# A change to a kernel

A Trainium2 kernel in raw Bass for eight cores. Each change is traced through the code before it is run; then its result is given, and at the end why.

## The inputs

From the reference program:

~~~python
D_MODEL = 1024
BATCH = 1
SEQ = 1024
DEPTH = 1
CHUNK = 64
Q_BLOCK = 128
HEAD_DIM = D_MODEL // 16
N_HEADS_DIFF = D_MODEL // 256
N_HEADS_SB = D_MODEL // 128
DIFF_QK_WIDTH = N_HEADS_DIFF * 2 * HEAD_DIM
DIFF_V_WIDTH = N_HEADS_DIFF * 2 * HEAD_DIM
SB_WIDTH = N_HEADS_SB * HEAD_DIM
N_BRANCHES = 2
IN_WIDTH = 2 * DIFF_QK_WIDTH + DIFF_V_WIDTH + 3 * SB_WIDTH + N_BRANCHES * D_MODEL
D_FF = ((8 * D_MODEL // 3 + 255) // 256) * 256
CONV_WIDTH = 3
N_BUCKETS = 32
MAX_DISTANCE = 128
NORM_EPS = 1e-6
kernel_name = "hybrid_diff_stickbreak_convffn_block"
_drawn_inputs = setup_inputs
def setup_inputs(seed: int = 0) -> dict:
    key = jax.random.key(seed)
    ks = jax.random.split(key, 20)
    f32 = jnp.float32
    nrm = lambda k, shape, s: jax.random.normal(k, shape, f32) * s
    return {
        "x": nrm(ks[0], (BATCH, SEQ, D_MODEL), 1.0),
        "norm_mix_g": 1.0 + nrm(ks[1], (DEPTH, D_MODEL), 0.02),
        "w_in": nrm(ks[2], (DEPTH, D_MODEL, IN_WIDTH), D_MODEL ** -0.5),
        "diff_lambda_q1": nrm(ks[3], (DEPTH, HEAD_DIM), 0.1),
        "diff_lambda_k1": nrm(ks[4], (DEPTH, HEAD_DIM), 0.1),
        "diff_lambda_q2": nrm(ks[5], (DEPTH, HEAD_DIM), 0.1),
        "diff_lambda_k2": nrm(ks[6], (DEPTH, HEAD_DIM), 0.1),
        "diff_subln_g": 1.0 + nrm(ks[7], (DEPTH, 2 * HEAD_DIM), 0.02),
        "rel_bias": nrm(ks[8], (N_BUCKETS, N_HEADS_DIFF), 0.5),
        "w_branch_diff": nrm(ks[9], (DEPTH, DIFF_V_WIDTH, D_MODEL), DIFF_V_WIDTH ** -0.5),
        "w_branch_sb": nrm(ks[10], (DEPTH, SB_WIDTH, D_MODEL), SB_WIDTH ** -0.5),
        "w_out": nrm(ks[11], (DEPTH, D_MODEL, D_MODEL), D_MODEL ** -0.5),
        "norm_ffn_g": 1.0 + nrm(ks[12], (DEPTH, D_MODEL), 0.02),
        "w_ffn_up": nrm(ks[13], (DEPTH, D_MODEL, 2 * D_FF), D_MODEL ** -0.5),
        "ffn_conv_w": nrm(ks[14], (DEPTH, CONV_WIDTH, D_FF), CONV_WIDTH ** -0.5),
        "ffn_conv_b": nrm(ks[15], (DEPTH, D_FF), 0.02),
        "w_ffn_down": nrm(ks[16], (DEPTH, D_FF, D_MODEL), D_FF ** -0.5),
        "norm_final_g": 1.0 + nrm(ks[17], (D_MODEL,), 0.02),
    }
def setup_inputs(seed=0):
    import zlib
    import numpy as np
    out = dict(_drawn_inputs(seed))
    spreads = {}
    factors = {'norm_mix_g': 2.876,
     'diff_lambda_q1': 4.769,
     'diff_lambda_k1': 3.463,
     'diff_lambda_q2': 8.0,
     'diff_subln_g': 6.245,
     'norm_ffn_g': 4.03,
     'ffn_conv_b': 5.586,
     'norm_final_g': 2.871}
    for name, (base, spread) in spreads.items():
        noise = np.random.default_rng([zlib.crc32(name.encode()), seed]).standard_normal(out[name].shape)
        drawn = base * np.exp(spread * noise) if base else spread * noise
        out[name] = __import__('jax').numpy.asarray(drawn.astype(out[name].dtype))
    for name, factor in factors.items():
        out[name] = (out[name] * factor).astype(out[name].dtype)
    return out
~~~

## The kernel

This version passes the check below. Parts that the changes do not touch are left out, as marked.

~~~python
from contextlib import ExitStack
import numpy as np
import concourse.bass as bass
from concourse import mybir
CORES = 8
P = 128
D = 1024
S = 1024
KT = D // P
HD = D // 16
OWN = S // CORES
HALO = 2
Q = OWN + HALO
Q0 = S - Q
MAP = 32
HROWS = MAP + 2 * HALO
NH = 4
NPAIR = 4
CHUNK = 64
D_FF = ((8 * D // 3 + 255) // 256) * 256
NF = D_FF // P
NB = 32
WIN = 2 * P
EPS = 1e-6
LAMBDA_INIT = 0.2
SCALE = HD ** -0.5
NEG = -1e30
dt = mybir.dt
f32, f32r = dt.float32, dt.float32r
ACT = mybir.ActivationFunctionType
ALU = mybir.AluOpType
AX = mybir.AxisListType
PACK = [("sb_mask", 2 * Q), ("pad", KT), ("real", KT), ("keep", 1), ("g_ffn", KT), ("g_sub", 1),
        ("conv_w", 3 * NF), ("conv_b", NF), ("far", NH), ("far_h", 2)]
DQ, DK, DV, SQ, SK, SV, GATE = 0, 512, 1024, 1536, 2048, 2560, 3072
HELD = 5
DOWN_LAG = 3
B_GROUP = 4
B_GROUPS = [(g, min(B_GROUP, NF - g)) for g in range(0, NF, B_GROUP)]
B_LATE = 2
def weight_slots():
    s = []
    def k_blocks(fam, a, b):
        s.extend([("K", fam, i) for i in range(a, b)])
    def v_halves(fam, u):
        s.extend([("V", fam, u, h) for h in range(2)])
    def one(*slot):
        s.append(slot)
# ... lines 49 to 81 left out
SLOTS = weight_slots()
NS = len(SLOTS)
FIRST_OUT = SLOTS.index(("out", 0))
FIRST_HELD = SLOTS.index(("gate", 2 * KT - HELD))
LAST_VALUE = SLOTS.index(("V", "s", 1, 1))
RAW_A, RAW_B, PAIRS = 4, 12, 3
SHARED = LAST_VALUE + 1
WARM_UP = 18
EARLY = 4
SPLIT = [n for n, s in enumerate(SLOTS) if s[0] in ("K", "V", "b", "down")]
FFN_SPLIT = SPLIT.index(LAST_VALUE) + 1
def pair_places():
    at, before, last = [], [], {}
    for i in range(len(SPLIT)):
        at.append(i % PAIRS if i < FFN_SPLIT else (i - FFN_SPLIT) % (PAIRS + B_LATE))
        before.append(last.get(at[i]))
        last[at[i]] = i
    return at, before
PAIR_AT, PAIR_BEFORE = pair_places()
def raw_places():
    at, fills, last, out = [], {}, {}, []
    for n in range(NS):
        turn = (n - SHARED) % (RAW_A + RAW_B)
        at.append(n % RAW_A if n < SHARED else (SHARED + turn) % RAW_A if turn < RAW_A else turn)
    for n, b in enumerate(at):
        out.append((b, fills.get(b, 0), last.get(b)))
        fills[b] = fills.get(b, 0) + 1
        last[b] = n
    return out
RAW_AT = raw_places()
def build(nc, t, out):
    ctx = ExitStack()
    def sem(name):
        return ctx.enter_context(nc.semaphore(name))
    def sbuf(stack, name, shape, dtype=f32):
        return stack.enter_context(nc.sbuf_tensor(name, shape, dtype))
    with ctx:
        PS = ctx.enter_context(nc.psum_tensor("PS", [P, 8, 512], f32))
        RA = sbuf(ctx, "RA", [P, RAW_A, 1024])
        WA = sbuf(ctx, "WA", [P, PAIRS, 2, 1024], f32r)
# ... lines 122 to 140 left out
        RBQ = sbuf(ctx, "RBQ", [P, Q])
# ... lines 142 to 152 left out
        QF = sbuf(ctx, "QF", [P, 2, Q])
        XO = sbuf(ctx, "XO", [P, KT, Q])
        HQ = sbuf(ctx, "HQ", [P, KT, Q])
        Y = sbuf(ctx, "Y", [P, NH + NPAIR, Q])
        one = ExitStack()
        HT = sbuf(one, "HT", [P, 2, KT, S], f32r)
        two = ExitStack()
        KB = [sbuf(two, f"K{i}", [P, 2, S], f32r) for i in range(4)]
        four = ExitStack()
        VS = [sbuf(four, f"VS{i}", [P, KT, NPAIR // 2, 2 * P], f32r) for i in range(2)]
        four.close()
        VB = []
# ... lines 165 to 168 left out
        QD = sbuf(three, "QD", [P, NH, 2, Q], f32r)
        QZ = sbuf(three, "QZ", [P, 2, NH, HROWS], f32r)
        BT = sbuf(three, "BT", [P, NH, WIN])
        BTH = sbuf(three, "BTH", [HROWS, 2, WIN])
        RB = sbuf(three, "RB", [P, S])
        PR = sbuf(three, "PR", [P, 2, S])
        AT = sbuf(three, "AT", [P, KT, Q])
        DG = AT[:, :, 0:P]
        HS = sbuf(three, "HS", [P, KT, 2 * HALO])
        HA = sbuf(three, "HA", [P, KT, 2 * HALO])
        three.close()
        three = ExitStack()
        QB = sbuf(three, "QB", [P, NPAIR, 2, 2 * Q], f32r)
        ZC = sbuf(three, "ZC", [P, 4, 2 * Q])
        AB = sbuf(three, "AB", [P, 2, 2 * Q])
        WF = sbuf(three, "WF", [P, 3, 2 * Q])
        WX = sbuf(three, "WX", [P, 3, 2, 2 * Q], f32r)
        YT = sbuf(three, "YT", [P, 2, Q])
        SPR = sbuf(three, "SPR", [P, 4, 2, 2 * Q], f32r)
        SU = sbuf(three, "SU", [P, 2, NH * Q])
# ... lines 189 to 191 left out
        XT = sbuf(two, "XT", [P, KT, S])
        SQX = sbuf(two, "SQX", [P, 3, S])
# ... lines 194 to 199 left out
        MM = sbuf(two, "MM", [P, KT, Q])
# ... lines 201 to 203 left out
        RS = sbuf(two, "RS", [P, 2, Q])
        junk = sbuf(two, "junk", [P, 512])
        XR = sbuf(two, "XR", [P, D])
        ZR = sbuf(two, "ZR", [P, D])
        ZG = X1S.rearrange("p k q -> p (k q)")[:, 0:512]
        GF = sbuf(two, "GF", [P, D])
        FA = sbuf(two, "FA", [P, 2, Q])
        FC = sbuf(two, "FC", [P, 2, OWN])
        BR = sbuf(two, "BR", [P, 2, B_GROUP * P])
        HX = sbuf(two, "HX", [P, 2, KT, OWN], f32r)
        rst = sbuf(two, "rst", [P, 1])
        WL = sbuf(two, "WL", [P, B_LATE, 2, 1024], f32r)
        FP = sbuf(two, "FP", [P, 2, OWN])
        GH = sbuf(two, "GH", [P, 4, 2, OWN], f32r)
# ... lines 218 to 220 left out
        RBW = sbuf(one, "RBW", [P, RAW_B, 1024])
        GD = sbuf(one, "GD", [P, KT, Q])
        GS = sbuf(one, "GS", [P, KT, Q])
        TD = sbuf(one, "TD", [P, KT, Q])
# ... lines 225 to 254 left out
        b_ar, b_wh, b_we, b_wl = sem("b_arg"), sem("b_weight_hi"), sem("b_weight"), sem("b_weight_lo")
        v_hi, b_y1, b_y2 = sem("pr_values_hi"), sem("b_y_crossed"), sem("b_y_added")
        b_av, b_y = sem("b_av"), sem("b_y")
        m_sg, m_td0 = sem("m_sigmoid"), sem("m_diff_gated")
        m_mm, m_g, m_m = sem("m_products"), sem("m_gated"), sem("m_merged")
# ... lines 260 to 274 left out
        def raw(n):
            b = RAW_AT[n][0]
            return RA[:, b, :] if b < RAW_A else RBW[:, b - RAW_A, :]
        def pair(n):
            b = PAIR_AT[SPLIT.index(n)]
            return WA[:, b] if b < PAIRS else WL[:, b - PAIRS]
        def w_loaded(n):
            return raw_ld[RAW_AT[n][0]], 16 * (RAW_AT[n][1] + 1)
# ... lines 283 to 294 left out
        def split_done(n):
            return (e_lo, n + 3) if n < 2 else (w_lo, SPLIT.index(n) - 1)
        def raw_free(n):
            return split_done(n) if n in SPLIT else multiplied(n)
        def wait_weights(pe, n):
            if n in SPLIT:
                pe.wait_ge(*split_done(n))
            else:
                pe.wait_ge(*w_loaded(n))
        def w_view(n, k):
            if n in SPLIT:
                return pair(n).rearrange("p h (k c) -> p h k c", k=k)
            return raw(n).rearrange("p (k c) -> p k c", k=k)
# ... lines 308 to 330 left out
        NG = len(groups)
        LAST_KV = max(g for g in range(NG) if groups[g][0] in "KV") + 1
        OUT_BANK = [4, 5, 6, 7, 0, 1, 2, 3]
        def read(g):
            values = groups[g][0] == "V"
            return p_evv if values else p_evd, sum(1 for e in groups[:g + 1] if (e[0] == "V") == values)
        def wait_bank(pe, g):
            before = [e for e in range(g) if groups[e][4] == groups[g][4]]
            if before:
                pe.wait_ge(*read(before[-1]))
        def last_group(*key):
            return max(g for g in range(NG) if groups[g][:len(key)] == key)
# ... lines 343 to 345 left out
        def read_late():
            steps.extend([("ev", g) for g in late])
            late.clear()
        def split_to(end):
            ahead = SPLIT[split_at[0]:end]
            split_at[0] = max(split_at[0], end)
            return [("hi", m) for m in ahead], [("lo", m) for m in ahead]
# ... lines 353 to 385 left out
        def diff_pair(u):
            i = 3 * u
            return [[("score", i, 0)], [], [("turn", i)], [("score", i + 1, 0), ("score", i + 1, 1)], [], [],
                    [("turn", i + 1)], [], [("av", i + 1)], [("score", i + 2, 0), ("score", i + 2, 1)], [], [],
                    [("turn", i + 2)], [], [("av", i + 2)] + ([("zero_q",)] if u else [])]
        NT = NPAIR * KT
        tiles = [(p, j) for p in range(NPAIR) for j in reversed(range(KT))]
        at = {s: [n for n, x in enumerate(SLOTS[:FIRST_OUT]) if x[:2] == s] for s in
              (("K", "d"), ("V", "d"), ("Q", "d"), ("K", "s"), ("V", "s"), ("Q", "s"))}
        n = 0
        def project_to(end, fill=()):
            nonlocal n
            fill = list(fill)
            while n < end:
                project(n, fill)
                n += 1
            for x in fill:
                steps.extend(x)
# ... lines 404 to 429 left out
        def stream(*more):
            nonlocal n
            steps.append((SLOTS[n][0], n, SLOTS[n][-1]) if SLOTS[n][0] != "gate" else ("mm", n, 0))
            steps.extend(more)
            n += 1
        def stream_halves(*more):
            nonlocal n
            first, count = n, len(more) // 2
            for half in range(2):
                for x in range(count):
                    m = first + x
                    if half == 0:
                        n += 1
                    steps.append((SLOTS[m][0], m, SLOTS[m][-1], half))
                    steps.extend(more[count * half + x])
        def add_steps(b):
            return ([("add_x", b)] if b < KT else []) + ([("norm_x", b - 1)] if b else [])
# ... lines 447 to 492 left out
        def bank(b, w=512):
            return PS[:, b, 0:w]
        def two_banks(b):
            return PS[:, b:b + 2, :].rearrange("p a s -> p (a s)")
        def item(i):
            u, r = divmod(i, 3)
            return (HROWS if r == 0 else P), u, r - 1
        def heads_to(i):
            return 2 * (i // 3) + max(i % 3, 1) - 1
        def halo_cols(c):
            return PS[:, 4:6, 0:4 * HROWS].rearrange("p a (k c) -> p a k c", k=4)[:, :, :, c:c + 2 * HALO]
        def z_read(x):
            def masked(y):
                return tiles[y][1] >= KT - 2
            return b_zm if masked(x) else b_zc, sum(1 for y in range(x + 1) if masked(y) == masked(x))
        def so_banks(i):
            b = (4 + 2 * i) % 8
            return PS[:, b:b + 2, 0:Q]
        def value_his(u, k):
            return VS[u][:, k, :, :].rearrange("p a (r s c) -> p (a r) s c", r=2, s=2)[:, :, 0, :]
        def value_los(u, k):
            return VS[u][:, k, :, :].rearrange("p a (r s c) -> p (a r) s c", r=2, s=2)[:, :, 1, :]
        def sb_view(b):
            return PS[:, b, 0:2 * Q].rearrange("p (h q) -> p h q", h=2)
        with nc.Block() as block:
            @block.sync
            def _(sp):
                def x_load(k):
                    sp.dma_start(XT[:, k, :], t["xt"][k]).then_inc(x_ld[k], 16)
                def w_load(n):
                    if RAW_AT[n][2] is not None:
                        sp.wait_ge(*raw_free(RAW_AT[n][2]))
                    if RAW_AT[n][0] >= RAW_A and RAW_AT[n][1] == 0:
                        sp.wait_ge(p_mm, LAST_KV)
                    sp.dma_start(raw(n), t["weights"][n]).then_inc(w_loaded(n)[0], 16)
                def early_load(n):
                    sp.dma_start(raw(n)[:, 0:EARLY * P], t["weights"][n][:, 0:EARLY * P]).then_inc(e_ld[n], 16)
                def rest_load(n):
                    sp.dma_start(raw(n)[:, EARLY * P:], t["weights"][n][:, EARLY * P:]).then_inc(w_loaded(n)[0], 16)
# ... lines 532 to 565 left out
                def h_piece(k, at):
                    act.activation(HT[:, 0, k, at], XT[:, k, at], ACT.Copy, scale=g_mix[:, k:k + 1]).then_inc(h_hi, 1)
                def early(n):
                    act.wait_ge(e_ld[n], 16)
                    act.activation(pair(n)[:, 0, 0:EARLY * P], raw(n)[:, 0:EARLY * P], ACT.Copy).then_inc(e_hi, 1)
                def rest(n):
                    act.wait_ge(*w_loaded(n))
                    act.activation(pair(n)[:, 0, EARLY * P:], raw(n)[:, EARLY * P:], ACT.Copy).then_inc(e_hi, 1)
                def square(k):
                    if k >= 4:
                        act.wait_ge(s_acc, k - 3)
                    to = SQX[:, k % 3, :] if k else acc[:, :]
                    act.activation(to, XT[:, k, :], ACT.Square).then_inc(s_sq, 1)
                def hi(n):
                    i = SPLIT.index(n)
                    act.wait_ge(*w_loaded(n))
                    if PAIR_BEFORE[i] is not None:
                        act.wait_ge(*multiplied(SPLIT[PAIR_BEFORE[i]]))
                    act.activation(pair(n)[:, 0, :], raw(n), ACT.Copy).then_inc(w_hi, 1)
# ... lines 585 to 603 left out
                def scales():
                    for c in range(2):
                        act.wait_ge(s_bc, c + 1)
                        act.activation(RB[:, c * 512:(c + 1) * 512], bank(4 + c), ACT.Ln, bias=eps[:, 0:1],
                                       scale=1.0 / D).then_inc(s_rt, 1)
                    act.wait_ge(s_rt, 2)
                    act.activation(RB[:, :], RB[:, :], ACT.Exp, scale=-0.5).then_inc(s_rb, 1)
                    act.wait_ge(s_rb, 1)
                    act.activation(RBQ[:, :], RB[:, Q0:S], ACT.Copy).then_inc(s_rb, 1)
                    act.wait_ge(s_lam, 2)
                    act.activation(lam_e[:, :], lam_s[:, :], ACT.Exp).then_inc(s_lame, 1)
# ... lines 615 to 646 left out
                def score(i, n):
                    rows, _, r = item(i)
                    m = 2 * i + n
                    act.wait_ge(d_mx, m + 1)
                    if i:
                        act.wait_ge(d_tr, 2 * i)
                    act.activation(PR[0:rows, n, :], two_banks(4 + 2 * n)[0:rows, :], ACT.Exp,
                                   bias=nmax[0:rows, n:n + 1],
                                   accum_out=esum[0:rows, n:n + 1]).then_inc(d_ex, 1 if r >= 0 else 2)
# ... lines 656 to 670 left out
                def av(i):
                    _, u, r = item(i)
                    h = 2 * u + r
                    act.wait_ge(d_o, h + 1)
                    act.activation(Y[:, h, :], bank(6, Q), ACT.Copy).then_inc(d_y, 1)
                def subln():
                    act.wait_ge(d_y, NH)
                    act.activation(SU[:, 0, :].rearrange("p (h q) -> p h q", h=NH), Y[:, 0:NH, :],
                                   ACT.Square).then_inc(n_sq, 1)
                    act.wait_ge(n_ss, 1)
                    for c in range(2):
                        act.activation(SU[:, 1, c * 2 * Q:(c + 1) * 2 * Q], bank(6 + c, 2 * Q), ACT.Ln,
                                       bias=eps[:, 0:1], scale=1.0 / P).then_inc(n_rt, 1)
                    act.wait_ge(n_rt, 2)
                    act.activation(SU[:, 1, :], SU[:, 1, :], ACT.Exp, scale=-0.5).then_inc(n_rc, 1)
# ... lines 686 to 707 left out
                def sigmoid():
                    act.wait_ge(*read(NG - 1))
                    for gates in (GD, GS):
                        act.activation(gates[:, :, :], gates[:, :, :], ACT.Sigmoid).then_inc(m_sg, 1)
                def norm_x(b):
                    act.wait_ge(o_x, b + 1)
                    act.activation(H2[:, b, :], X1[:, b, :], ACT.Copy, scale=g_ffn[:, b:b + 1]).then_inc(r_h, 1)
                    act.activation(X1S[:, b, :], X1[:, b, :], ACT.Square).then_inc(r_sq, 1)
                    act.activation(HX[:, 0, b, :], X1[:, b, HALO:Q], ACT.Copy,
                                   scale=g_ffn[:, b:b + 1]).then_inc(r_xh, 1)
                def norm2():
                    act.preload_act_table_set("natural_log_exp_and_others")
                    act.wait_ge(r_ss, 1)
                    act.activation(RS[:, 0, :], bank(6, Q), ACT.Ln, bias=eps[:, 0:1], scale=1.0 / D).then_inc(r_rt, 1)
                    act.wait_ge(r_rt, 1)
                    act.activation(RS[:, 1, :], RS[:, 0, :], ACT.Exp, scale=-0.5).then_inc(r_rc, 1)
                def conv(f):
                    act.wait_ge(f_as, f + 1)
                    if f >= 2:
                        act.wait_ge(f_p, f - 1)
                    act.activation(FC[:, f % 2, :], FA[:, f % 2, HALO:Q], ACT.Identity,
                                   scale=conv_w[:, 2, f:f + 1], bias=conv_b[:, f:f + 1]).then_inc(f_c0, 1)
                def gelu(f):
                    c = FC[:, f % 2, :]
                    act.wait_ge(f_c2, f + 1)
                    act.activation(c, c, ACT.Gelu).then_inc(f_g, 1)
                def b_rows(g):
                    act.wait_ge(f_b, sum(B_GROUPS[g]))
                    act.wait_ge(r_rw, 1)
                    if g >= 2:
                        act.wait_ge(f_bt, g - 1)
                    w = B_GROUPS[g][1] * P
                    act.activation(BR[:, g % 2, 0:w], bank(2 * (g % 2) + 1, w), ACT.Copy,
                                   scale=rst[:, 0:1]).then_inc(f_bs, 1)
                def product(f):
                    act.wait_ge(f_p, f + 1)
                    if f >= 4:
                        act.wait_ge(f_dn, f - 3)
                    act.activation(GH[:, f % 4, 0, :], FP[:, f % 2, :], ACT.Copy).then_inc(f_h, 1)
# ... lines 747 to 769 left out
            def _(dve):
                def h_piece(k, at, count):
                    dve.wait_ge(h_hi, count)
                    dve.scalar_tensor_tensor(HT[:, 1, k, at], XT[:, k, at], g_mix[:, k:k + 1],
                                             HT[:, 0, k, at].bitcast(f32), ALU.mult, ALU.subtract).then_inc(h_lo, 1)
                def early(n, at, count):
                    dve.wait_ge(e_hi, count)
                    dve.tensor_tensor(pair(n)[:, 1, at], raw(n)[:, at], pair(n)[:, 0, at].bitcast(f32),
                                      ALU.subtract).then_inc(e_lo, 1)
                def add(k):
                    dve.wait_ge(s_sq, k + 1)
                    if k > 1:
                        dve.wait_ge(s_acc, k - 1)
                    dve.tensor_tensor(acc[:, :], acc[:, :], SQX[:, k % 3, :], ALU.add).then_inc(s_acc, 1)
                def lo(n):
                    dve.wait_ge(w_hi, SPLIT.index(n) - 1)
                    dve.tensor_tensor(pair(n)[:, 1, :], raw(n), pair(n)[:, 0, :].bitcast(f32),
                                      ALU.subtract).then_inc(w_lo, 1)
# ... lines 788 to 793 left out
                    h_piece(k, slice(0, S), k + 2)
                    if k == 3:
                        early(0, slice(EARLY * P, D), 3)
                        early(1, slice(EARLY * P, D), 4)
                    if k >= 3:
                        add(k - 2)
                lo(SPLIT[2])
                add(KT - 2)
                add(KT - 1)
                def scales():
                    dve.wait_ge(s_rb, 1)
                    dve.wait_ge(s_mem, 7)
                    dve.tensor_tensor(DG, RB[:, :].rearrange("p (k c) -> p k c", k=KT),
                                      ident[:, :].rearrange("p (a c) -> p a c", a=1).to_broadcast((P, KT, P)),
                                      ALU.mult).then_inc(s_dg, 1)
                    dve.wait_ge(s_dg, 1)
                    dve.tensor_reduce(rr[:, 1, :], DG, AX.X, ALU.add).then_inc(s_rr, 1)
                    dve.wait_ge(c_ld, 2 * 16)
                    dve.tensor_tensor(lam_v[:, 0:4:2, :], lam_v[:, 0:4:2, :], lam_v[:, 1:4:2, :],
                                      ALU.mult).then_inc(s_lam, 1)
                    dve.wait_ge(s_lam, 1)
                    dve.tensor_reduce(lam_s[:, :], lam_v[:, 0:4:2, :], AX.X, ALU.add).then_inc(s_lam, 1)
                    dve.wait_ge(s_rr, 1)
                    dve.tensor_tensor(rr[:, 2, :], rr[:, 1, :], real, ALU.mult).then_inc(s_re, 1)
                def bias():
                    dve.wait_ge(s_lame, 1)
                    dve.scalar_tensor_tensor(lam[:, :], lam_e[:, 0:1], LAMBDA_INIT, lam_e[:, 1:2],
                                             ALU.add, ALU.subtract).then_inc(s_lam, 1)
                    dve.wait_ge(s_lam, 3)
                    dve.tensor_scalar(sign[MAP:2 * MAP, :], lam[MAP:2 * MAP, :], -1.0, None,
                                      ALU.mult).then_inc(s_lam, 1)
                    dve.tensor_scalar(g_sub_s[:, :], g_sub[:, :], 1.0 - LAMBDA_INIT, None, ALU.mult).then_inc(s_lam, 1)
                    dve.wait_ge(bt_ld, 4 * 16)
                    for h in range(NH):
                        dve.scalar_tensor_tensor(BT[:, h, :], BT[:, h, :], far[:, h:h + 1], PR[:, 0, 0:WIN],
                                                 ALU.subtract, ALU.add).then_inc(s_bt, 1)
                    for u in range(2):
                        dve.scalar_tensor_tensor(BTH[:, u, :], BTH[:, u, :], far_h[:, u:u + 1],
                                                 PR[0:HROWS, 1, 0:WIN], ALU.subtract, ALU.add).then_inc(s_bt, 1)
                def ev(g):
                    kind, fam, i, part, b = groups[g]
                    at = slice(part * 512, (part + 1) * 512)
                    if kind == "V":
                        if fam == "s":
                            dve.wait_ge(v_hi, 4 * i + part + 1)
                            for x in range(2):
                                k = 2 * part + x
                                got = PS[:, b, x * 256:(x + 1) * 256].rearrange("p (h c) -> p h c", h=4)
                                last = dve.scalar_tensor_tensor(value_los(i, k), got, rr[:, 2, k:k + 1],
                                                                value_his(i, k).bitcast(f32), ALU.mult, ALU.subtract)
                            last.then_inc(p_evv, 1)
                        return
                    dve.wait_ge(p_mm, g + 1)
                    if kind == "K":
                        if fam == "d":
                            if g == 0:
                                dve.wait_ge(s_rb, 1)
                            dve.tensor_tensor(bank(b), bank(b), RB[:, at], ALU.mult).then_inc(p_sc, 1)
                        dve.wait_ge(k_hi, sum(1 for e in groups[:g + 1] if e[0] == "K"))
                        dve.tensor_tensor(KB[i][:, 1, at], bank(b), KB[i][:, 0, at].bitcast(f32),
                                          ALU.subtract).then_inc(p_evd, 1)
                    elif kind == "Q":
                        if (fam, i) == ("d", 0):
                            dve.wait_ge(s_rb, 2)
                        dve.scalar_tensor_tensor(QF[:, i % 2, :], bank(b, Q), SCALE, RBQ[:, :],
                                                 ALU.mult, ALU.mult).then_inc(p_evd, 1)
                        if fam == "d":
                            dve.wait_ge(q_hi, 2 * i + 2)
                            dve.tensor_tensor(QD[:, i, 1, :], QF[:, i % 2, :], QD[:, i, 0, :].bitcast(f32),
                                              ALU.subtract).then_inc(q_lo, 1)
                            dve.wait_ge(q_lo, 2 * i + 1)
                            for r in range(2):
                                rows, c = slice(64 * r, 64 * r + 64), MAP * r + HALO * (i % 2)
                                last = dve.tensor_copy(QZ[rows, :, i, c:c + HALO],
                                                       QD[rows, i, :, 0:HALO].bitcast(f32))
                            last.then_inc(q_lo, 1)
                        for r in range(2 if fam == "s" else 0):
                            rows, at = slice(64 * r, 64 * r + 64), slice(r * Q, (r + 1) * Q)
                            dve.wait_ge(q_hi, 2 * (NH + i) + r + 1)
                            dve.tensor_tensor(QB[rows, i, 1, at], QF[rows, i % 2, :],
                                              QB[rows, i, 0, at].bitcast(f32), ALU.subtract).then_inc(q_ls, 1)
                    elif kind == "diff_out":
                        dve.tensor_copy(TD[:, 2 * i:2 * i + 2, :], bank(b, 2 * Q).rearrange("p (a q) -> p a q", a=2)
                                        ).then_inc(p_evd, 1)
                    else:
                        gate = GD[:, i, :] if i < KT else GS[:, i - KT, :]
                        dve.tensor_tensor(gate, bank(b, Q), RBQ[:, :], ALU.mult).then_inc(p_evd, 1)
                def score(i, n):
                    rows, u, r = item(i)
                    m = 2 * i + n
                    dve.wait_ge(d_sc, m + 1)
                    if m >= 2:
                        dve.wait_ge(d_ex, m - 1)
                    else:
                        dve.wait_ge(s_bt, NH + 2)
                    z = two_banks(4 + 2 * n)[0:rows, :]
                    win = BT[:, 2 * u + r, :] if r >= 0 else BTH[:, u, :]
                    far_z = z[:, 0:S - WIN].rearrange("p (k c) -> p k c", c=P)
                    far_pad = pad[0:rows, 0:KT - 2].rearrange("p (k a) -> p k a", a=1).to_broadcast((rows, KT - 2, P))
                    for c, (part, bias) in enumerate(((far_z, far_pad), (z[:, S - WIN:], win))):
                        dve.tensor_tensor_reduce(part, part, bias, 1.0, 3 * NEG, ALU.add, ALU.max,
                                                 accum_out=mx2[0:rows, n, c:c + 1]).then_inc(d_m, 1 if r >= 0 else 2)
                    dve.wait_ge(d_m, 2 * m + (2 if r >= 0 else 4))
                    dve.tensor_reduce(nmax[0:rows, n:n + 1], mx2[0:rows, n, :], AX.X, ALU.max,
                                      negate=True).then_inc(d_mx, 1 if r >= 0 else 2)
                    if r < 0:
                        dve.wait_ge(d_ex, 2 * i + 2)
                        dve.reciprocal(rinv[0:rows, 0:1], esum[0:rows, 0:1]).then_inc(d_ri, 1)
                        dve.wait_ge(d_ri, i + 1)
                        dve.wait_ge(s_lam, 4)
                        dve.tensor_tensor(rlam[0:rows, :], rinv[0:rows, 0:1], sign[0:rows, :],
                                          ALU.mult).then_inc(d_rl, 1)
                        dve.wait_ge(d_rl, i + 1)
                        dve.tensor_scalar(PR[0:rows, 0, :], PR[0:rows, 0, :], rlam[0:rows, 0:1], None,
                                          ALU.mult).then_inc(d_a, 1)
                    if n == 0:
                        return
                    p0, p1 = PR[0:rows, 0, :], PR[0:rows, 1, :]
                    dve.wait_ge(d_ex, 2 * i + 2)
                    dve.reciprocal(rinv[0:rows, :], esum[0:rows, :]).then_inc(d_ri, 1)
                    dve.wait_ge(d_ri, i + 1)
                    dve.wait_ge(s_lam, 3)
                    dve.tensor_scalar(rlam[0:rows, :], rinv[0:rows, 1:2], lam[0:rows, 0:1], None,
                                      ALU.mult).then_inc(d_rl, 1)
                    dve.wait_ge(d_rl, i + 1)
                    dve.tensor_scalar(p1, p1, rlam[0:rows, 0:1], None, ALU.mult).then_inc(d_p1, 1)
                    dve.wait_ge(d_p1, 2 * u + r + 1)
                    dve.scalar_tensor_tensor(p0, p0, rinv[0:rows, 0:1], p1, ALU.mult, ALU.subtract).then_inc(d_a, 1)
                def turn_(i):
                    _, u, r = item(i)
                    if r < 0:
                        dve.wait_ge(d_h2, u + 1)
                        if u:
                            dve.wait_ge(d_hc, 2 * u)
                        dve.tensor_tensor(HA[:, :, :].rearrange("p (a k) c -> p a k c", a=2), halo_cols(0),
                                          HS[:, :, :].rearrange("p (a k) c -> p a k c", a=2),
                                          ALU.add).then_inc(d_hs, 1)
                        return
                    h = 2 * u + r
                    dve.wait_ge(d_tr, 2 * i + 2)
                    if h:
                        dve.wait_ge(d_o, h)
                    dve.tensor_copy(AT[:, 4:8, HALO:Q], bank(5).rearrange("p (k q) -> p k q", k=4)).then_inc(d_t1, 1)
                def sub_y(h):
                    dve.wait_ge(n_rc, 1)
                    dve.wait_ge(s_lam, 5)
                    dve.scalar_tensor_tensor(Y[:, h, :], Y[:, h, :], g_sub_s[:, 0:1],
                                             SU[:, 1, h * Q:(h + 1) * Q], ALU.mult, ALU.mult).then_inc(n_y, 1)
                def y_of(p):
                    for r in range(2):
                        b = (7, 3)[r]
                        dve.tensor_reduce(YT[0:64, 0, :], PS[64:P, b, 0:2 * Q].rearrange("p (a q) -> p q a", a=2),
                                          AX.X, ALU.add).then_inc(b_y1, 1)
                        dve.wait_ge(b_y1, 2 * p + r + 1)
                        dve.tensor_tensor(YT[0:64, 1, :], PS[0:64, b, Q:2 * Q], YT[0:64, 0, :], ALU.add).then_inc(b_y2, 1)
                        dve.wait_ge(b_y2, 2 * p + r + 1)
                        last = dve.tensor_tensor(Y[64 * r:64 * r + 64, NH + p, :], PS[0:64, b, 0:Q], YT[0:64, 1, :],
                                                 ALU.add)
                    last.then_inc(b_y, 1)
                def sb(s):
                    if 0 <= s + 3 < NT:
                        x = s + 3
                        j = tiles[x][1]
                        if j >= KT - 2:
                            dve.wait_ge(b_z, x + 1)
                            if x >= 4:
                                dve.wait_ge(b_ar, x - 3)
                            m = sb_mask[:, j - (KT - 2):j - (KT - 2) + 1, :].to_broadcast((P, 2, Q))
                            dve.scalar_tensor_tensor(ZC[:, x % 4, :].rearrange("p (h q) -> p h q", h=2),
                                                     sb_view(4 + x % 2), rr[:, 1, j:j + 1], m,
                                                     ALU.mult, ALU.add).then_inc(b_zm, 1)
                        dve.wait_ge(*z_read(x))
                        if x >= 2:
                            dve.wait_ge(b_sl, x - 1)
                        dve.tensor_scalar(AB[:, x % 2, :].bitcast(dt.int32), ZC[:, x % 4, :].bitcast(dt.int32),
                                          0x7FFFFFFF, None, ALU.bitwise_and).then_inc(b_ab, 1)
                    if 0 <= s < NT:
                        dve.wait_ge(b_ti, s + 1)
                        if s >= 3:
                            dve.wait_ge(b_av, s - 2)
                        dve.tensor_tensor(WF[:, s % 3, :], ZC[:, s % 4, :], bank(6, 2 * Q),
                                          ALU.subtract).then_inc(b_ar, 1)
                    if 0 <= s - 2 < NT - 1 and tiles[s - 2][1] == 0:
                        dve.wait_ge(b_av, s - 1)
                        y_of(tiles[s - 2][0])
                    if 0 <= s + 2 < NT:
                        x = s + 2
                        dve.wait_ge(b_ln, x + 1)
                        dve.scalar_tensor_tensor(AB[:, x % 2, :], ZC[:, x % 4, :], 0.0, AB[:, x % 2, :],
                                                 ALU.max, ALU.add).then_inc(b_sp, 1)
                        dve.wait_ge(b_sp, x + 1)
                        if x >= 4:
                            dve.wait_ge(b_ti, x - 2)
                        dve.tensor_copy(SPR[:, x % 4, 0, :], AB[:, x % 2, :]).then_inc(b_sh, 1)
                        dve.wait_ge(b_sh, x + 1)
                        dve.tensor_tensor(SPR[:, x % 4, 1, :], AB[:, x % 2, :], SPR[:, x % 4, 0, :].bitcast(f32),
                                          ALU.subtract).then_inc(b_sl, 1)
                def y_last():
                    dve.wait_ge(b_av, NT)
                    y_of(NPAIR - 1)
                def sigmoid():
                    dve.wait_ge(m_sg, 1)
                    dve.tensor_tensor(TD[:, :, :], TD[:, :, :], GD[:, :, :], ALU.mult).then_inc(m_td0, 1)
                def merge(i):
                    at = slice(2 * i, 2 * i + 2)
                    dve.wait_ge(m_mm, 2 * i + 2)
                    dve.wait_ge(m_sg, 2)
                    if i:
                        dve.wait_ge(m_m, i)
                    dve.tensor_tensor(T2[:, :, :], so_banks(i), GS[:, at, :], ALU.mult).then_inc(m_g, 1)
                    dve.wait_ge(m_g, i + 1)
                    dve.wait_ge(m_td0, 1)
                    dve.tensor_tensor(MM[:, at, :], T2[:, :, :], TD[:, at, :], ALU.add).then_inc(m_m, 1)
                def add_x(b):
                    dve.wait_ge(o_mm, b + 1)
                    dve.wait_ge(xo_ld, 16)
                    dve.tensor_tensor(X1[:, b, :], bank(OUT_BANK[b], Q), XO[:, b, :], ALU.add).then_inc(o_x, 1)
                def norm_x(b):
                    dve.wait_ge(r_xh, b + 1)
                    dve.scalar_tensor_tensor(HX[:, 1, b, :], X1[:, b, HALO:Q], g_ffn[:, b:b + 1],
                                             HX[:, 0, b, :].bitcast(f32), ALU.mult, ALU.subtract).then_inc(r_xl, 1)
                def norm2():
                    dve.wait_ge(r_rc, 1)
                    dve.tensor_scalar(RS[:, 1, 0:HALO], RS[:, 1, 0:HALO], keep[:, 0:1], None,
                                      ALU.mult).then_inc(r_kp, 1)
                    dve.tensor_tensor(junk[:, 0:P], RS[:, 1, HALO:Q], ident[:, :], ALU.mult).then_inc(r_dg, 1)
                    dve.wait_ge(r_dg, 1)
                    dve.tensor_reduce(rst[:, :], junk[:, 0:P], AX.X, ALU.add).then_inc(r_rw, 1)
                def read_a(f):
                    dve.wait_ge(f_a, f + 1)
                    dve.wait_ge(r_kp, 1)
                    if f >= 2:
                        dve.wait_ge(f_c2, f - 1)
                    dve.tensor_tensor(FA[:, f % 2, :], bank(2 * (f % 2), Q), RS[:, 1, :], ALU.mult).then_inc(f_as, 1)
                def conv(f):
                    a, c = FA[:, f % 2, :], FC[:, f % 2, :]
                    dve.wait_ge(f_c0, f + 1)
                    dve.scalar_tensor_tensor(c, a[:, 1:1 + OWN], conv_w[:, 1, f:f + 1], c,
                                             ALU.mult, ALU.add).then_inc(f_c1, 1)
                    dve.wait_ge(f_c1, f + 1)
                    dve.scalar_tensor_tensor(c, a[:, 0:OWN], conv_w[:, 0, f:f + 1], c,
                                             ALU.mult, ALU.add).then_inc(f_c2, 1)
                def product(f):
                    g, i = divmod(f, B_GROUP)
                    dve.wait_ge(f_g, f + 1)
                    dve.wait_ge(f_bt, g + 1)
                    if f >= 2:
                        dve.wait_ge(f_l, f - 1)
                        dve.wait_ge(f_h, f - 1)
                    dve.tensor_tensor(FP[:, f % 2, :], FC[:, f % 2, :],
                                      PS[:, 6 + g % 2, i * P:(i + 1) * P], ALU.mult).then_inc(f_p, 1)
                    dve.wait_ge(f_h, f + 1)
                    dve.tensor_tensor(GH[:, f % 4, 1, :], FP[:, f % 2, :], GH[:, f % 4, 0, :].bitcast(f32),
                                      ALU.subtract).then_inc(f_l, 1)
                def rows():
                    dve.wait_ge(x_tr, 2)
                    dve.tensor_copy(XR[:, :], two_banks(4)).then_inc(x_rd, 1)
                def final():
                    dve.wait_ge(gf_ld, 16)
                    dve.wait_ge(x_rd, 1)
                    for c in range(2):
                        at = slice(c * 512, (c + 1) * 512)
                        dve.wait_ge(f_o, c + 1)
                        dve.tensor_tensor(ZR[:, at], bank(4 + c), XR[:, at], ALU.add).then_inc(o_z, 1)
                    dve.wait_ge(o_sq, 1)
                    dve.tensor_scalar(ssq[:, 2:3], ssq[:, 0:1], 1.0 / D, EPS, ALU.mult, ALU.add).then_inc(o_su, 1)
                    dve.wait_ge(o_rs, 1)
                    dve.scalar_tensor_tensor(ZR[:, 0:512], ZR[:, 0:512], rrow[:, 0:1], GF[:, 0:512],
                                             ALU.mult, ALU.mult).then_inc(o_y[0], 1)
                run = {"ev": ev, "score": score, "turn": turn_, "scales": scales, "bias": bias,
                       "sub_y": sub_y, "sb": sb, "y_last": y_last, "sigmoid": sigmoid,
                       "merge": merge, "add_x": add_x, "norm_x": norm_x, "norm2": norm2,
                       "read_a": read_a, "conv": conv, "product": product, "rows": rows,
                       "final": final, "lo": lo}
                for step in [x for x in steps if x[0] != "lo" or SPLIT.index(x[1]) > 2]:
                    if step[0] in run:
                        run[step[0]](*step[1:])
            @block.gpsimd
            def _(pool):
                pool.memset(ones[:, :], 1.0).then_inc(s_mem, 1)
                pool.memset(eps[:, :], EPS).then_inc(s_mem, 1)
                pool.memset(sign[:, :], 1.0).then_inc(s_mem, 1)
                pool.memset(ident[:, :], 0.0).then_inc(s_mem, 1)
                pool.memset(tri[:, :], 1.0).then_inc(s_mem, 1)
                pool.memset(QZ[:, :, :, :].rearrange("p a h c -> p (a h c)").bitcast(f32), 0.0).then_inc(s_mem, 1)
                pool.wait_ge(s_mem, 6)
                pool.affine_select(out=ident[:, :], in_=ident[:, :], compare_op=ALU.not_equal, fill=1.0,
                                   base=0, pattern=[[-1, P]], channel_multiplier=1).then_inc(s_mem, 1)
                pool.affine_select(out=tri[:, :], in_=tri[:, :], compare_op=ALU.is_ge, fill=0.0,
                                   base=0, pattern=[[-1, P]], channel_multiplier=1).then_inc(s_tri, 1)
                pool.wait_ge(g_ld, 16)
                pool.wait_ge(xo_ld, 16)
                for k in range(KT):
                    pool.tensor_scalar(HQ[:, k, :], XO[:, k, :], g_mix[:, k:k + 1], None, ALU.mult).then_inc(h_q, 1)
                def zero_q():
                    pool.wait_ge(d_mx, 12)
                    pool.memset(QB[:, :, :, :].rearrange("p a h c -> p (a h c)").bitcast(f32),
                                0.0).then_inc(s_z, 1)
                def av(i):
                    _, u, r = item(i)
                    h = 2 * u + r
                    pool.wait_ge(d_hs, u + 1)
                    if h:
                        pool.wait_ge(d_o, h)
                    pool.tensor_copy(AT[:, :, 0:HALO], HA[:, :, HALO * r:HALO * r + HALO]).then_inc(d_hc, 1)
                def final():
                    pool.wait_ge(gf_ld, 16)
                    pool.wait_ge(r_ss, 1)
                    pool.wait_ge(o_z, 2)
                    pool.tensor_tensor(ZG, ZR[:, 512:1024], GF[:, 512:1024], ALU.mult).then_inc(o_g, 1)
                def sb(s):
                    if 0 <= s - 1 < NT:
                        x = s - 1
                        pool.wait_ge(b_we, x + 1)
                        pool.tensor_tensor(WX[:, x % 3, 1, :], WF[:, x % 3, :], WX[:, x % 3, 0, :].bitcast(f32),
                                           ALU.subtract).then_inc(b_wl, 1)
                run = {"zero_q": zero_q, "sb": sb, "final": final}
                for step in steps:
                    if step[0] == "turn" and item(step[1])[2] >= 0:
                        av(step[1])
                    elif step[0] in run:
                        run[step[0]](*step[1:])
            @block.tensor
            def _(pe):
                pe.wait_ge(s_mem, 1)
                for _ in range(WARM_UP):
                    pe.matmul(bank(4, P), ones[:, :], ones[:, :], start=True, stop=True)
                def row_sums():
                    pe.wait_ge(s_acc, KT - 1)
                    for c in range(2):
                        pe.matmul(bank(4 + c), ones[:, :], acc[:, c * 512:(c + 1) * 512],
                                  start=True, stop=True).then_inc(s_bc, 1)
                def first_keys(n, k):
                    w = w_view(n, KT)
                    for c in range(2):
                        h_at = k + 2 if k else c + 1
                        for i, j in ((0, 0), (1, 0), (0, 1)):
                            if (i, j) == (0, 0):
                                pe.wait_ge(h_hi, h_at)
                                if k in (0, EARLY):
                                    pe.wait_ge(e_hi, n + 1 + (2 if k else 0))
                            elif i:
                                if k in (0, EARLY):
                                    pe.wait_ge(e_lo, n + 1 + (2 if k else 0))
                            else:
                                pe.wait_ge(h_lo, h_at)
                            last = pe.matmul(bank(groups[2 * n + c][4]), w[:, i, k, :],
                                             HT[:, j, k, c * 512:(c + 1) * 512],
                                             start=k == 0 and i == j, stop=k == KT - 1 and j == 1)
                        if k == KT - 1:
                            last.then_inc(p_mm, 1)
                def mm(n, part):
                    s = SLOTS[n]
                    kind = s[0]
                    if n == 0:
                        for k in range(KT):
                            first_keys(0, k)
                            first_keys(1, k)
                        return
                    if n == 1:
                        return
                    if part == 0:
                        if s[:2] == ("V", "s"):
                            wait_weights(pe, n - 1)
                        wait_weights(pe, n)
                    if s[:2] == ("V", "s"):
                        g = group_of[n, part // 2]
                        if part % 2 == 0:
                            wait_bank(pe, g)
                        for kh in range(2):
                            w = w_view(n - 1 + kh, 4)
                            for k in range(4):
                                for i, j in ((0, 0), (0, 1), (1, 0)):
                                    last = pe.matmul(PS[:, groups[g][4], part % 2 * 256:(part % 2 + 1) * 256],
                                                     HT[:, j, 4 * kh + k, part * P:(part + 1) * P], w[:, i, k, :],
                                                     start=part % 2 == 0 and kh == 0 and k == 0 and i == j,
                                                     stop=kh == 1 and k == 3 and i == 1, skip_group_check=True)
                        if part % 2:
                            last.then_inc(p_mm, 1)
                    elif kind == "K":
                        c, kh = divmod(part, 2)
                        g = group_of[n, c]
                        w = w_view(n, KT)
                        if kh == 0:
                            wait_bank(pe, g)
                        for k in range(4 * kh, 4 * kh + 4):
                            for i, j in ((0, 0), (0, 1), (1, 0)):
                                last = pe.matmul(bank(groups[g][4]), w[:, i, k, :],
                                                 HT[:, j, k, c * 512:(c + 1) * 512],
                                                 start=k == 0 and i == j, stop=k == KT - 1 and i == 1)
                        if kh:
                            last.then_inc(p_mm, 1)
                    elif kind == "V":
                        kh = s[3]
                        g = group_of[n, part]
                        w = w_view(n, 4)
                        if kh == 0:
                            wait_bank(pe, g)
                            if groups[g][4] >= 4 and part >= 2:
                                pe.wait_ge(s_rt, part - 1)
                        for x in range(2):
# ... lines 1195 to 1226 left out
                def wait_turned(i):
                    _, u, r = item(i)
                    if r < 0:
                        pe.wait_ge(d_hs, u + 1)
                    else:
                        pe.wait_ge(d_t0, 2 * u + r + 1)
                        pe.wait_ge(d_t1, 2 * u + r + 1)
# ... lines 1234 to 1261 left out
                def heads_before(i):
                    return order_av.get(i, 0)
# ... lines 1264 to 1269 left out
                def turn_(i):
                    rows, u, r = item(i)
                    pe.wait_ge(d_a, i + 1)
                    for j in range(KT):
                        probs = PR[0:rows, 0, j * P:(j + 1) * P]
                        o = PS[:, 4 + j // 4, j % 4 * rows:(j % 4 + 1) * rows]
                        last = pe.transpose(o, probs, ident[0:rows, 0:rows])
                        if j % 4 == 3:
                            last.then_inc(d_tr, 1)
                def av(i):
                    _, u, r = item(i)
                    h = 2 * u + r
                    wait_turned(i)
                    pe.wait_ge(d_hc, h + 1)
                    pe.wait_ge(*read(last_group("V", "d", u)))
                    for j in range(KT):
                        last = pe.matmul(bank(6, Q), VB[u][:, j, r * P:(r + 1) * P], AT[:, j, :],
                                         start=j == 0, stop=j == KT - 1)
                    last.then_inc(d_o, 1)
                def subln():
                    pe.wait_ge(n_sq, 1)
                    for c in range(2):
                        last = pe.matmul(bank(6 + c, 2 * Q), ones[:, :], SU[:, 0, c * 2 * Q:(c + 1) * 2 * Q],
                                         start=True, stop=True)
                    last.then_inc(n_ss, 1)
                def sb(s):
# ... lines 1296 to 1309 left out
                    if 0 <= s - 2 < NT:
# ... lines 1311 to 1313 left out
                        if j == KT - 1:
                            pe.wait_ge(*read(last_group("V", "s", p // 2)))
                            if p:
                                pe.wait_ge(b_y, p)
                            else:
                                pe.wait_ge(*read(max(g for g in range(NG) if groups[g][4] == 3)))
# ... lines 1320 to 1341 left out
                def sb_out(n, i):
                    w = w_view(n, NPAIR)
                    wait_weights(pe, n)
                    if i == 0:
                        pe.wait_ge(b_y, NPAIR)
                    for c in range(2):
                        b = 2 * i + c
                        if b == 4:
                            pe.wait_ge(*read(NG - 1))
                        for k in range(NPAIR):
                            last = pe.matmul(bank((4 + b) % 8, Q), w[:, k, c * P:(c + 1) * P], Y[:, NH + k, :],
                                             start=k == 0, stop=k == NPAIR - 1)
                        last.then_inc(m_mm, 1)
                def tiles_of(half):
                    return range(KT) if half is None else range(half * KT // 2, (half + 1) * KT // 2)
                def out_(n, b, half=None):
                    w = w_view(n, KT)
                    wait_weights(pe, n)
                    pe.wait_ge(m_g, b // 2 + 1)
                    for k in tiles_of(half):
                        if b == 0:
                            pe.wait_ge(m_m, k // 2 + 1)
                        last = pe.matmul(bank(OUT_BANK[b], Q), w[:, k, :], MM[:, k, :],
                                         start=k == 0, stop=k == KT - 1)
                    if half != 0:
                        last.then_inc(o_mm, 1)
                def norm2():
                    for k in range(KT):
                        pe.wait_ge(r_sq, k + 1)
                        last = pe.matmul(bank(6, Q), ones[:, :], X1S[:, k, :], start=k == 0, stop=k == KT - 1)
                    last.then_inc(r_ss, 1)
# ... lines 1373 to 1404 left out
                def b_turn(g):
                    pe.wait_ge(f_bs, g + 1)
                    if g >= 2:
                        pe.wait_ge(f_p, (g - 1) * B_GROUP)
                    else:
                        pe.wait_ge(r_rt, 1)
                        pe.wait_ge(o_x, KT)
                    for i in range(B_GROUPS[g][1]):
                        last = pe.transpose(PS[:, 6 + g % 2, i * P:(i + 1) * P],
                                            BR[:, g % 2, i * P:(i + 1) * P], ident[:, :])
                    last.then_inc(f_bt, 1)
                def rows():
                    pe.wait_ge(o_x, KT)
                    for k in range(KT):
                        last = pe.transpose(PS[:, 4 + k // 4, k % 4 * P:(k % 4 + 1) * P], X1[:, k, HALO:Q],
                                            ident[:, :])
                        if k % 4 == 3:
                            last.then_inc(x_tr, 1)
# ... lines 1423 to 1448 left out
    def tiled(w, c, width=P):
        return w[:, c:c + width].reshape(-1, P, width).transpose(1, 0, 2).reshape(P, 1024)
# ... lines 1451 to 1475 left out
def bucket(rel):
    half = NB // 2
    n = abs(rel)
    b = n if n < 8 else max(b for b in range(8, half) if n ** 8 >= 8 ** 8 * 16 ** (b - 8))
    return b + (half if rel > 0 else 0)
def halo_rows(x):
    out = np.zeros((HROWS, *x.shape[2:]), x.dtype)
    for m in range(2):
        out[MAP * m:MAP * m + 2 * HALO] = x.reshape(2 * HALO, *x.shape[2:])
    return out
# ... lines 1486 to 1501 left out
def kernel(**inputs):
# ... lines 1503 to 1538 left out
    for name, v in in_maps[0].items():
        tensors[name[3:]] = nc.dram_tensor(name, v.shape, mybir.dt.from_np(v.dtype), kind="ExternalInput").ap()
    out = nc.dram_tensor("out_y", (OWN, D), f32, kind="ExternalOutput").ap()
# ... lines 1542 to 1545 left out
~~~

## The check

Each version is built for the chip and then run in the instruction-level simulator with its race detector on. The run must end, and the outputs must be finite and agree with the reference within bounds. A version can fail by a data race, a semaphore race, a deadlock, NaN or inf, wrong values, a read of memory that it has not written, or a refusal by the build. The simulator fills memory that was never written with NaN and refuses most reads of bytes that still belong to an earlier tile. The race detector takes semaphore waits and drains, with what follows from them, as order. Queue order serves between TensorE's matmuls and transposes, except in the row-tile case below; on another engine it does not order a compute instruction's write after an earlier compute instruction's read, whatever the distance. It also counts as data races, when nothing orders them, two engines on one PSUM bank and 32-partition quadrant, reads included; two matmuls from different row tiles of one tiling mode into one bank and quadrant; and two Pool instructions in which different Q7 cores both read or both write the same 16 partitions, the cores being counted from each operand's start partition. A wait on an engine's compute instruction covers its earlier compute instructions. Most reads of SBUF or PSUM bytes last written under another tensor's name are refused, padding included.

## Change 1, to the kernel above

~~~diff
--- before.py
+++ after.py
@@ -991,6 +991,8 @@
                 def y_last():
                     dve.wait_ge(b_av, NT)
                     y_of(NPAIR - 1)
+                    dve.wait_ge(b_y, NPAIR)
+                    dve.tensor_tensor_scan(YT[:, 0, ::-1], YT[:, 0, ::-1], YT[:, 0, ::-1], 1.0, ALU.mult, ALU.bypass).then_inc(b_y1, 1)
                 def sigmoid():
                     dve.wait_ge(m_sg, 1)
                     dve.tensor_tensor(TD[:, :, :], TD[:, :, :], GD[:, :, :], ALU.mult).then_inc(m_td0, 1)
~~~

### Trace

1. The diff has one hunk, in the vector engine's `y_last`. After `y_of(NPAIR - 1)` it adds `dve.wait_ge(b_y, NPAIR)` and a `tensor_tensor_scan` whose output and both inputs are `YT[:, 0, ::-1]`, with initial 1.0 and ops mult and bypass, incrementing `b_y1` by 1. It touches SBUF buffer `YT` ([P, 2, Q], Q = 130) on all 128 partitions, and semaphores `b_y` and `b_y1`.

2. Who writes `YT`? In `y_of`, `dve.tensor_tensor_reduce`-like work is `dve.tensor_reduce(YT[0:64, 0, :], PS[64:P, b, ...]...)` and `dve.tensor_tensor(YT[0:64, 1, :], PS[0:64, b, Q:2 * Q], YT[0:64, 0, :], ALU.add)`. Both name partitions 0 to 63 only. The final write goes to `Y[64 * r:64 * r + 64, NH + p, :]`, which is another tensor. No printed line writes `YT[64:128, ...]`.

3. Question: can an unseen line initialise `YT[64:P, 0, :]`? `YT` is allocated in the second `three` stack, over space that the first one (`QD`, `QZ`, `BT`, `PR` and others) used after `three.close()`. The gpsimd block is printed in full: its memsets go to `ones`, `eps`, `sign`, `ident`, `tri`, `QZ` and `QB`. None names `YT`. The vector block's left-out lines 788 to 793 lie in the opening calls of `h_piece` and `early`, long before the `YT` phase. The scalar gaps hold `ev`, `turn_`, `sb` and similar helpers around lines 585 to 707. Those lines are not visible, yet the only use of `YT` printed is the 64-partition scratch of `y_of`, and nothing reads its upper half.

4. What do those bytes hold? `YT` shares addresses with tensors of the closed `three` stack, such as attention buffers that were written on 128 partitions. The check refuses most reads of bytes last written under another tensor's name. If the bytes were never written they are NaN-filled. Either way the scan reads `YT[64:128, 0, 0:130]`, bytes with no write under the name `YT`. The first operand read already meets this, on the single call to `y_last`.

5. Semaphore ordering of the new instruction: `b_y` gets one increment per `y_of`, from `last.then_inc(b_y, 1)`. For p = 0 to 3 it reaches 4 = NPAIR, so the wait is met by the vector engine's own earlier instruction. There is no deadlock. That wait covers the earlier vector instructions, including the read of `YT[0:64, 1, :]` and the write and read of `YT[0:64, 0, :]`, so no race on the lower half follows.

6. Increment of `b_y1`: each `y_of` adds 2, so after p = 3 it stands at 8, and the waits are `2 * p + r + 1`, at most 8. The added increment makes 9, and no printed wait on `b_y1` follows. The previous increment to 8 was already waited on by `dve.wait_ge(b_y1, 8)`. It is ordered, with no semaphore race.

7. Is the operand legal? The step is -1 along the free dimension and dim 0 still steps one row over 128 partitions. Both SBUF inputs start in quadrant 0, so the different-quadrant refusal that the Trainium skill's VectorE page gives for `tensor_tensor_scan` does not apply. fp32 is element-aligned: the start at element 129 is a multiple of 4 bytes. In and out are the same pattern, element by element, and the scan is a two-tensor op outside the 2-port modes, so its in-place order raises no overlap of halves. The Trainium skill does not say whether `bypass` as the second scan op, or a reversed view, is turned down by the builder. With bypass as op1 the state would be a running product, but nobody reads the result.

8. Would the result reach an output? `YT` is not read after the last `y_of`. `sb_out` reads `Y[:, NH + k, :]`, not `YT`. On the lower half alone the instruction would be dead work. A running product of 130 values could underflow or vary, without effect on the result.

9. Later tensors over these bytes: the left-out allocations and `two` buffers such as `XT` or `MM` may share the space, and a later write by another engine would have to follow the scan. Whatever the answer to that question, the read itself is already faulty.

10. Weighing: the waits close, the quadrant rule closes, and the count of `b_y1` closes. What remains is the range: `YT[:, 0, ::-1]` names 128 partitions where only 64 were ever written under that name. That is certain on every schedule. The other candidates are a builder refusal of the scan's form, and a race with whatever later occupies the bytes; both are less certain. The forecast is a refused read of bytes never written as `YT`.

Verdict before the run: it reads memory that it has not written, or goes out of bounds (chance of passing: 4 in 100).

### Result

The version read memory that it had not written, or went out of bounds.

~~~text
RuntimeError: Attempt to read data for sbuf tensor YT (id: 58) accessed memory that's potentially conflicting with
  - AT (line 117, 
~~~

## Trying a fix

Step 4 finds it. The message names `YT` (id 58) and lists `AT` as the potential conflict, cut after line 117. The scan reads all 128 partitions, while `y_of` writes only 0 to 63. Restricting all three operands to `0:64` keeps the scan.

~~~diff
--- before.py
+++ after.py
@@ -993,5 +993,6 @@
                     y_of(NPAIR - 1)
                     dve.wait_ge(b_y, NPAIR)
-                    dve.tensor_tensor_scan(YT[:, 0, ::-1], YT[:, 0, ::-1], YT[:, 0, ::-1], 1.0, ALU.mult, ALU.bypass).then_inc(b_y1, 1)
+                    dve.tensor_tensor_scan(YT[0:64, 0, ::-1], YT[0:64, 0, ::-1], YT[0:64, 0, ::-1], 1.0,
+                                           ALU.mult, ALU.bypass).then_inc(b_y1, 1)
                 def sigmoid():
                     dve.wait_ge(m_sg, 1)
~~~

Every byte read is now written by `y_of`, and the wait for `b_y` at 4 covers its writes and reads. `b_y1` ends at 9 with no later printed wait. The scan follows the last `b_y` increment, so a later tensor on these bytes could race with it. The printed sizes likely place `YT` above the final tensors. Hidden layout lines and the scan's own handling of `bypass` or the reversed view remain the smaller risks. Chance of passing: 85 in 100.

The patched version passed the check.

The pass confirms that the scan on partitions 0 to 63 reads only bytes written as `YT`, and that its form, its wait and its increment are accepted; the patched version was not run on a chip. The patch cures the fault and gives up the scan's upper 64 partitions. The placing of `YT` above the final tensors is a guess at left-out lines that the pass does not prove. No other printed place needs mending.

## Why change 1 failed

The case is decided by the check's stated rule that most reads of bytes last written under another tensor's name are refused. Before the change, every printed access of `YT` stayed within the 64 partitions that `y_of` writes, so what an earlier tensor had left in the upper half did no harm. On a chip the failing scan would take those stale bytes and write a product back into scratch that no printed line reads, so by the printed lines only the checker objects (not run).

The trace in hindsight. The forecast was right, and by the true cause. Step 2 decided it, with the range that both writers of `YT` name. Step 3 left the unseen lines open, and step 4 left open whether the upper bytes were never written or were another tensor's. The message points to another tensor's bytes. One side remark is false: step 9 names `XT` among later tensors, but `x_load` fills it and `h_piece` reads it at the start of the kernel, before `YT` is used. The forecast does not rest on it. The rest of step 9 depends on left-out allocations; the patched version drew no race report there. It keeps the scan's ops, its in-place form and its reversed view, so step 7's doubt about a builder refusal is settled for that form. Its `b_y` wait and `b_y1` increment are also unchanged, in line with steps 5 and 6.

To carry over. When an added instruction reads a buffer, above all one laid over closed allocations, compare the bytes that it reads, by partition and along the free dimension, with those that earlier writes under that buffer's own name cover.
